# A change to a kernel

A Trainium2 kernel in raw Bass. Each change is traced through the code before it is run; then its result is given, and at the end why.

## The inputs

From the reference program:

~~~python
D_MODEL = 1024
BATCH = 1
SEQ = 128
DEPTH = 2
DEC_BATCH = 1
DEC_SEQ = 512
PAST_LEN = 128
GRID_W = 64
N_EVEN = (DEPTH + 1) // 2
N_ODD = DEPTH // 2
D_MIX = D_MODEL
D_A = D_MIX // 2
H_A = 4
DH_A = D_A // H_A
CHUNK = 128
D_RG = D_MIX // 2
H_RG = 8
BLK_RG = D_RG // H_RG
CONV_W = 4
RG_C = 8.0
HEAD_DIM = 64
N_HEADS = D_MIX // HEAD_DIM
N_KV = 4
GQA = N_HEADS // N_KV
WINDOW = 128
QBLK = 128
ROPE_BASE = 10000.0
D_FF = 4 * D_MODEL
N_MOD = 6
EPS = 1e-6
NEG_INF = -1e30
kernel_name = 'hybrid_dit_gmlp_rglru_swa_step'
~~~

The reference program's inputs, by name, type and shape:

~~~text
x_prompt: float32 [1, 128, 1024]
x_sample: float32 [1, 512, 1024]
c: float32 [1, 1024]
state_rglru: float32 [1, 1, 2, 512]
cache_k: float32 [1, 1, 128, 4, 64]
cache_v: float32 [1, 1, 128, 4, 64]
c_ctx: float32 [1024]
w_mod: float32 [2, 1024, 6144]
b_mod: float32 [2, 6144]
norm_mix_pre: float32 [2, 1024]
norm_mix_post: float32 [2, 1024]
norm_ffn_pre: float32 [2, 1024]
norm_ffn_post: float32 [2, 1024]
w_ffn_in: float32 [2, 1024, 4096]
w_ffn_out: float32 [2, 4096, 1024]
w_in_even: float32 [1, 1024, 2048]
w_out_even: float32 [1, 1024, 1024]
gmlp_norm: float32 [1, 512]
gmlp_ws: float32 [1, 4, 128, 128]
gmlp_bs: float32 [1, 4, 128]
rg_conv_w: float32 [1, 2, 4, 512]
rg_conv_b: float32 [1, 2, 512]
rg_wa: float32 [1, 2, 8, 64, 64]
rg_ba: float32 [1, 2, 512]
rg_wi: float32 [1, 2, 8, 64, 64]
rg_bi: float32 [1, 2, 512]
rg_lambda: float32 [1, 2, 512]
w_qkv: float32 [1, 1024, 1536]
w_out_odd: float32 [1, 1024, 1024]
attn_sink: float32 [1, 16]
~~~

## The kernel

This version passes the check below. Parts that the changes do not touch are left out, as marked.

~~~python
from contextlib import ExitStack
import numpy as np
import concourse.bass as bass
from concourse import mybir
P = 128
D = 1024
KD = D // P
TT = 5
TOK = TT * P
LAT = 4
FF = 4 * D
FC = FF // 512
HD = 64
NKV = 4
N_MOD = 6
RAWN = 2
RING = 6
AS = 6
EPS = 1e-6
AWAY = {(0, 4, 1, 0): "h_first", (0, 4, 1, 1): "h_second", (0, 5, 0, 1): "gates", (1, 5, 0, 1): "gates", (1, 4, 0, 0): "y_first", (1, 4, 0, 1): "gates", (1, 4, 1, 1): "y_second"}
G_MIX, G_FFN, CW, CB, BA, BI, LAM, ST, BS, NCOL = 0, 16, 32, 64, 72, 80, 88, 96, 104, 108
def schedule():
    loads, steps = [], []
    n = dict(block=0, a=0, b=0, m=0)
    def load(kind, **spec):
        blocks = 0 if kind == "mod" else 2
        if kind == "mod":
            spec["away"] = AWAY.get((spec["layer"], spec["c"], spec["half"], spec["kh"]))
        loads.append(dict(kind=kind, first=n["block"], blocks=blocks, m=n["m"], **spec))
        n["block"] += blocks
        return len(loads) - 1
    def step(kind, uses_a=0, uses_b=0, uses_m=0, frees=0, **spec):
        s = dict(kind=kind, a=n["a"], b=n["b"], m=n["m"], split=[], **spec)
        n["a"] += uses_a
        n["b"] += uses_b
        n["m"] += uses_m
        if frees:
            done = n.setdefault("freed", 0)
            s["split"] = list(range(done + RING, done + RING + frees))
            n["freed"] = done + frees
        s["frees"] = frees
        steps.append(s)
        return s
    pend = []
    def flush():
        if pend:
            kind, layer, c, half, k = pend.pop()
            step(kind, uses_m=1, layer=layer, c=c, half=half, n=k)
    cb, nread, nvec = [0], [0], [0]
    def mod(layer, c, half):
        flush()
        ld = load("mod", layer=layer, c=c, half=half, kh=0, n=nread[0], vec=None)
        load("mod", layer=layer, c=c, half=half, kh=1, n=nread[0], vec=None)
        step("mod", uses_m=1, layer=layer, c=c, half=half, ld=ld, n=cb[0])
        pend.append(("modfin", layer, c, half, cb[0]))
        cb[0] += 1
        nread[0] += 1
    def vec_load(layer, c, half):
        v = nvec[0]
        nvec[0] += 1
        ld = load("mod", layer=layer, c=c, half=half, kh=0, n=None, vec=v)
        load("mod", layer=layer, c=c, half=half, kh=1, n=None, vec=v)
        return dict(v=v, ld=ld, half=(layer, c, half))
    def vec_sum(vec):
        flush()
        step("vsum", uses_m=1, v=vec["v"], n=cb[0])
        pend.append(("vfin", *vec["half"], cb[0]))
        cb[0] += 1
    def apair(what, tile, src, col, part=None, ld=None, norm=0, kh=0):
        if ld is None:
            ld = load("acols", src=src, col=col)
        j = loads[ld]["first"]
        if part == 0:
            return step("A", uses_a=0, what=what, tile=tile, j=j, parts=(0,), fin=False, norm=norm, kh=kh), ld
        return step("A", uses_a=2, frees=2, what=what, tile=tile, j=j, parts=(1,) if part == 1 else (0, 1), fin=True, norm=norm, kh=kh), ld
    def bgroup(what, nb, t, j, ph=None):
        step("B", uses_b=1, frees=4 if t == TT - 1 else 0, what=what, nb=nb, t=t, j=j, ph=ph)
    def bhalf(src, nb, kh):
        return loads[load("bcols", src=src, col=512 * nb, kh=kh)]["first"]
    def bload(src, nb):
        j = bhalf(src, nb, 0)
        bhalf(src, nb, 1)
        return j
    tcount = [0]
    def P_(ph, t, parts=("post", "pre")):
        for part in parts:
            if (part == "post" and ph) or (part == "pre" and ph < 4):
                step(part, ph=ph, t=t, yb=n["b"] - 1)
                if part == "pre" and ph != 2 and (t < TT - 1 or not ph):
                    step("norm", ph=ph, t=t)
    def T_(ph, t, cut=True, groups=False):
        step("T", uses_m=0 if groups else 2, uses_b=2 if groups else 0, ph=ph, t=t, tm=n["m"], tb=n["b"] if groups else None, n=tcount[0])
        if cut:
            cut_()
    def cut_():
        of = next(s for s in reversed(steps) if s["kind"] == "T")
        step("cut", ph=of["ph"], t=of["t"], tm=of["tm"], tb=of["tb"], n=tcount[0])
        tcount[0] += 1
    def normed(ph, t):
        behind = 3 if ph == 2 else 2
        if t >= behind:
            T_(ph, t - behind, cut=False)
        P_(ph, t, ("post",))
        if t >= behind:
            cut_()
        P_(ph, t, ("pre",))
        if ph == 2 and t:
            step("norm", ph=ph, t=t - 1)
    def gate_out(layer, c, half):
        step("gout", q=gate_no(layer, c, half))
    def gate_in(layer, c, half):
        step("gin", q=gate_no(layer, c, half), layer=layer, c=c, half=half)
    def ffn(layer, fillers, ahead=None, vec=()):
        fill, vec = list(fillers), list(vec)
        ph = 1 if layer == 0 else 3
        def tiles(nt, part=None, ld=None):
            ld = apair("ffn", nt + 32 * layer, ("w1", layer), nt * P, part, ld, ph)[1]
            steps[-1]["by_rows"] = nt == 4 * FC - 2
            return ld
        ld = tiles(0, 0)
# ... lines 121 to 123 left out
        step("norm", ph=ph, t=TT - 1)
        cut_()
        later.update(a=n["a"], b=n["b"], m=n["m"])
        steps.append(later)
        T_(ph, TT - 1, groups=True)
        ahead_ld = load("acols", src=("w1", layer), col=2 * P)
        mod(*fill.pop(0))
        tiles(0, 1, ld)
        tiles(2, None, ahead_ld)
        for c in range(FC):
            if c + 1 < FC:
                tiles(4 * c + 4)
            l0 = load("w2", layer=layer, c=c, kh=0)
# ... lines 137 to 179 left out
    ld = load("acols", src=("w_in",), col=1536)
# ... lines 181 to 198 left out
    def rg(tile, d):
        step("rg", uses_a=2, tile=tile, d=d)
    def root(tile):
        step("root", tile=tile)
    fill = [(0, 2, 0), (0, 2, 1), (0, 3, 0), (0, 3, 1)]
    after = {("v", 0): [(rg, 0, 0)], ("v", 1): [(rg, 0, 1), (mod, *fill[0])], ("v", 2): [(root, 0)], ("v", 4): [(rg, 1, 0)],
             ("u", 0): [(rg, 1, 1), (step, "vroot"), (mod, *fill[1])], ("u", 1): [(root, 1)], ("u", 2): [(rg, 2, 0), (mod, *fill[2])],
             ("u", 3): [(rg, 2, 1)], ("u", 4): [(root, 2)]}
    for what, nb in (("v", 1), ("u", 0)):
# ... lines 208 to 216 left out
    ld = load("acols", src=("w_in",), col=1024)
# ... lines 218 to 240 left out
    for nb in (0, 1):
# ... lines 242 to 259 left out
    def unit(kind, i, **uses):
        step(kind, n=i, g=units[i][0], t=units[i][1], **uses)
    def turn(i, kts):
        step("TR", uses_m=1 if i < NKV else 0, n=i, g=units[i][0], t=units[i][1],
             kts=[kt for kt in kts if kt < len(key_tiles(units[i][1]))])
# ... lines 265 to 292 left out
    def keys_turned(t, group=None):
        k_read[t] = n["m"]
        step("kT", uses_m=1, t=t, group=group)
    for nb in (2, 0, 1):
# ... lines 297 to 333 left out
    for i in range(NKV, last + 1):
        around(i)
    def wout(nb, t, j, **spec):
        bgroup("wout", nb, t, j, ph=3)
        steps[-1].update(spec)
    j0 = bload(("w_out_odd",), 0)
    wout(0, 0, j0, pt=True)
# ... lines 341 to 343 left out
    wout(0, 1, j0, pt=True)
# ... lines 345 to 348 left out
    for nb in (0, 1):
# ... lines 350 to 355 left out
            if nb:
                normed(3, t)
    ffn(1, [(1, 5, 0), (1, 5, 1)])
    mod_step = {ld: i for i, s in enumerate(steps) if s["kind"] == "mod" for ld in (s["ld"], s["ld"] + 1)}
    mod_step.update({s["vec"][1] + s["vec"][2] // 2: i for i, s in enumerate(steps) if s.get("vec")})
    ring = [i for i, ld in enumerate(loads) if not ld.get("away")]
    owner = [i for i, ld in enumerate(loads) for _ in range(ld["blocks"])]
    pending = [(i, j) for i, s in enumerate(steps) for j in s["split"] if j < n["block"]]
    nused = 0
    for s in steps:
        s["split"], s["soon"] = [], {}
        if s["kind"] == "B" and s["frees"]:
            s["used"] = nused
            nused += 2
    groups = [i for i, s in enumerate(steps) if s["kind"] == "B"]
    behind = {i: k for i, k in zip(groups, groups[1:]) if steps[i]["what"] == steps[k]["what"]}
    at = 0
    last_qkv = [i for i, s in enumerate(steps) if s["kind"] == "B" and s["what"] == "qkv"][-1]
    last_turn = [i for i, s in enumerate(steps) if s["kind"] == "cut" and s["ph"] == 2][-2]
    last_g2 = [i for i, s in enumerate(steps) if s["kind"] == "G2" and s["layer"] == 0][-1]
    last_values = [i for i, s in enumerate(steps) if s["kind"] == "PV"][-1]
    first_gates = next(i for i, s in enumerate(steps) if s["kind"] == "A" and s["what"] == "gate")
    second_gates = [i for i, s in enumerate(steps) if s["kind"] == "A" and s["what"] == "gate"][1]
    fourth_out = [i for i, s in enumerate(steps) if s["kind"] == "B" and s["what"] == "wout"][3]
    last_inputs = [i for i, s in enumerate(steps) if s["kind"] == "rg"][-1]
    for i, j in pending:
        rank = [b for w, b in pending if w == i].index(j)
        place = last_inputs if i == first_gates else behind.get(i, i) if rank > 1 else i
        if i == last_qkv and rank > 1:
            place = last_values
        if i == last_g2 and rank > 1:
            place = last_turn
        if i == second_gates:
            place = fourth_out
        if steps[i]["kind"] == "B" and steps[i]["what"] == "wout" and steps[i]["nb"] and rank < 2:
            place = next(k for k in range(i, len(steps)) if steps[k]["kind"] == "cut" and steps[k]["t"] == TT - 1)
        at = max([at, place] + [mod_step[ld] for ld in ring[max(0, ring.index(owner[j]) - 9):max(0, ring.index(owner[j]) - (0 if loads[owner[j] - 1].get("away") else 1))] if ld in mod_step])
        steps[at]["split"].append((j, steps[i]))
# ... lines 394 to 396 left out
def gate_no(layer, c, half):
    return 4 * layer + 2 * (c == 5) + half
def key_tiles(t):
    if t == 0:
        return [0]
    return sorted([TT] + list(range(max(1, t - 1), min(LAT, t + 1) + 1)), key=key_slot)
def key_slot(k):
    return {0: 0, 1: 1, 2: 2, TT: 3, 3: 4, 4: 5}[k]
def mask_start(t):
    return {0: P, 1: 2 * P, 4: 4 * P}.get(t, 0)
def pv_steps(n):
    return sum(len(key_tiles(t)) for t in range(1, TT) for _ in range(NKV) if t * NKV + _ < n)
def hybrid_step(nc, A):
    f32, f32r, bf16 = mybir.dt.float32, mybir.dt.float32r, mybir.dt.bfloat16
    ALU, ACT, AX = mybir.AluOpType, mybir.ActivationFunctionType, mybir.AxisListType
    LOADS, STEPS = schedule()
    ctx = ExitStack()
    with ctx:
        def sb(name, shape, dt=f32):
            return ctx.enter_context(nc.sbuf_tensor(name, shape, dt))
        def alias(name, shape, dt=f32):
            with nc.sbuf_tensor(name, shape, dt) as t:
                return t
        def sem(name):
            return ctx.enter_context(nc.semaphore(name))
        X = sb("X", [P, TT, D])
        EARLY_H = alias("EARLY_H", [P, 2 * KD * TOK])
        HH = sb("HH", [P, KD, TOK], f32r)
        HL = sb("HL", [P, KD, TOK], f32r)
        WHF = alias("WHF", [P, RING * 1024])
        WH = sb("WH", [P, RING, 1024], f32r)
        WL = sb("WL", [P, RING, 1024], f32r)
        RAW = sb("RAW", [P, RAWN, 2048])
        MX = alias("MX", [P, 2 * AS * TOK])
        MXR = alias("MXR", [P, 2 * AS * TOK], f32r)
        AH = sb("AH", [P, AS, TOK], f32r)
        AL = sb("AL", [P, AS, TOK], f32r)
        ACCR = alias("ACCR", [P, TT, D], f32r)
        ACC = sb("ACC", [P, TT, D])
        GG = sb("GG", [P, 4, D])
        QS = alias("QS", [P, 2, 512], f32r)
        HF = sb("HF", [P, KD, P])
        PART = sb("PART", [P, 512])
        Q2B = sb("Q2B", [P, 512])
        GC = sb("GC", [P, 8, 2, 4])
        GCB = sb("GCB", [P, 2, 2, 2, 4])
        GCN = sb("GCN", [P, 2, 2, 2, 4])
        IDN = sb("IDN", [P, P])
        CC = sb("CC", [P, 2, KD])
        CSG = sb("CSG", [P, 2, KD])
        CL = sb("CL", [P, KD, 32])
        MODC = sb("MODC", [P, 2, 4, KD, 2])
        PC = sb("PC", [P, NCOL])
        BC = sb("BC", [P, 2, N_MOD * KD])
        STAT = sb("STAT", [P, TT, 6])
        YSQ = sb("YSQ", [P, TT, 2])
        EPSC = sb("EPSC", [P, 1])
        MARK = sb("MARK", [P, 1])
        LG = sb("LG", [P, 4, 8])
        NCL = sb("NCL", [P, 8])
        NS = sb("NS", [P, 8])
        SV = sb("SV", [P, TT, 3])
        AST = sb("AST", [P, 2, 6, 4])
        SINK = sb("SINK", [P, 16])
        NSINK = sb("NSINK", [P, 16])
        ONES = sb("ONES", [P, 32])
        PS = ctx.enter_context(nc.psum_tensor("PS", [P, 8, 512], f32))
        PSF = PS[:, :, :].rearrange("p b n -> p (b n)")
        U = ACC[:, :, 0:512]
        V = ACC[:, :, 512:1024]
        XR = MX[:, 0:2560].rearrange("p (j n) -> p j n", j=4)
        GT = MX[:, 2560:5120].rearrange("p (j n) -> p j n", j=4)
        BD = MX[:, 5120:7168].rearrange("p (w d j n) -> p w d j n", w=2, d=2, j=4)
        GMN = MX[:, 7168:7680]
        YBH, YBL = (MXR[:, c:c + 2560].rearrange("p (j n) -> p j n", j=4) for c in (0, 2560))
        YAH, YAL = ACCR[:, :, 512:1024], MXR[:, 5120:7680].rearrange("p (t n) -> p t n", t=TT)
        VSUM = [GG[:, 1 - i, :].rearrange("p (v n) -> p v n", v=2) for i in (0, 1)]
        GGF = GG[:, :, :].rearrange("p v n -> p (v n)")
        RG = [GGF[:, i * TOK:(i + 1) * TOK] for i in range(6)]
        RR, II, TH = RG[0:2], RG[2:4], RG[4:6]
        WST, WSR = HF[:, 0:4, :], HF[:, 4:8, :]
        SHEET, SHEET2 = HF[0:NCOL, 0, :], HF[0:2 * N_MOD * KD, 1, :]
        KH = AH[:, :, :].rearrange("p s n -> p (s n)")[:, 0:3072].rearrange("p (g n) -> p g n", g=NKV)
        KL = AL[:, :, :].rearrange("p s n -> p (s n)")[:, 0:3072].rearrange("p (g n) -> p g n", g=NKV)
        QK2 = GGF[:, 0:512]
        ROPE = GGF[:, 512:1024].rearrange("p (w t n) -> p w t n", w=2, t=LAT)
        KTOK = GGF[:, 1024:2048].rearrange("p (s n) -> p s n", s=4)
        Q2 = [PART[:, :], Q2B[:, :]]
        Z = GGF.rearrange("p (u h n) -> p u h n", u=2, h=4)
        XCB = sb("XCB", [P, 2 * TOK])
        XC = [XCB[:, i * TOK:(i + 1) * TOK] for i in range(2)]
        YG = XCB[:, 0:D]
        MASK = XCB[:, 0:896]
        PT_LOAD = next(i for i, ld in enumerate(LOADS) if ld.get("src") == ("w_out_odd",)) + 1
        LAST = TT * NKV - 1
        def weights_t(i, kt):
            if i < NKV:
                return ACC[:, 0, 512 * (i % 2):512 * (i % 2) + 512]
            if i == LAST and kt:
                return HF[:, 4 * (kt - 1):4 * kt, :].rearrange("p h n -> p (h n)")
            if i == LAST:
                return RAW[:, RAW_NO[PT_LOAD] % RAWN, 512 * 3:512 * 4]
            return RAW[:, RAW_NO[PT_LOAD] % RAWN, 512 * kt:512 * kt + 512]
        def vv(t):
            c = AS * TOK * (t // 3) + 3072 + 256 * (t % 3)
            return MX[:, c:c + 256]
        def k_tok(t):
            return KTOK[:, {0: 0, TT: 1}.get(t, 2 + t % 2), :]
        HALF_H = KD * TOK // 2
        EARLY = {2: MX[:, 0:2048], 3: MX[:, 2048:4096], 4: GGF[:, 0:2048],
                 5: EARLY_H[:, HALF_H:HALF_H + 2048], 6: EARLY_H[:, 3 * HALF_H:3 * HALF_H + 2048],
                 7: GGF[:, 2048:4096]}
        PLACES = dict(h_first=EARLY_H[:, 0:2048], h_second=EARLY_H[:, HALF_H:HALF_H + 2048], gates=GGF[:, 2048:4096],
                      y_first=ACC[:, 1:3, :].rearrange("p t n -> p (t n)"), y_second=ACC[:, 3:5, :].rearrange("p t n -> p (t n)"))
        EARLY.update({i: PLACES[ld["away"]] for i, ld in enumerate(LOADS) if ld.get("away")})
        RAW_NO = {ld: r for r, ld in enumerate(i for i in range(len(LOADS)) if i not in EARLY)}
        RAW_LD = sorted(RAW_NO)
        early_in = {i: sem(f"early_in{i}") for i in EARLY}
        raw_in = [sem(f"raw_in{i}") for i in range(RAWN)]
# ... lines 516 to 523 left out
        b_ready = [sem(f"b_ready{i}") for i in range(2)]
# ... lines 525 to 530 left out
        dve_done, act_done = sem("dve_done"), sem("act_done")
# ... lines 532 to 535 left out
        ysum, xsum, x_new, xn_ready, yg_ready = sem("ysum"), sem("xsum"), sem("x_new"), sem("xn_ready"), sem("yg_ready")
# ... lines 537 to 547 left out
        l1_in = [sem(f"l1_in{i}") for i in range(4)]
# ... lines 549 to 551 left out
        qk_ready, v_done = sem("qk_ready"), sem("v_done")
# ... lines 553 to 565 left out
        def upto(eng, pair, n):
            eng.wait_ge(pair[n % 2], n // 2 + 1)
        def input_ready(eng, n):
            for half in (0, 1):
                eng.wait_ge(h_lo[half], n)
        HEAD, TAIL = slice(0, 256), slice(256, TOK)
        LAST_TURNS = {s["t"]: s["m"] + 1 for s in STEPS if s["kind"] == "T" and s["ph"] == 2}
        LAST_GATES = [s["a"] + 1 for s in STEPS if s["kind"] == "A" and s["what"] == "gate"][-1]
        FIRST_OUT = next(s["b"] for s in STEPS if s["kind"] == "B" and s["what"] == "wout")
        EARLY_OUT = [s["b"] for s in STEPS if s.get("pt")]
        CHUNK_B = [s["b"] + 1 for s in STEPS if s["kind"] == "G2" and s["t"] == TT - 1]
        PV_M = [s["m"] for s in STEPS if s["kind"] == "PV"]
        KT_M = [s["m"] for s in STEPS if s["kind"] == "kT"][-1]
        SHEET_M = [s["m"] for s in STEPS if s["kind"] == "sheet"][0]
        PART_M = [s["m"] for s in STEPS if s["kind"] in ("modfin", "vfin")]
        MOD_M = [s["m"] for s in STEPS if s["kind"] in ("mod", "vsum")]
        VSUM_M = [s["m"] for s in STEPS if s["kind"] == "vsum"]
        YA_M = [s["m"] for s in STEPS if s["kind"] == "ya"]
        Q_M = [s["m"] for s in STEPS if s["kind"] == "Q"]
        TR_M = [s["m"] for s in STEPS if s["kind"] == "TR" and s["n"] < NKV]
        GATE_PART = [s["m"] for s in STEPS if s["kind"] == "modfin" and (s["layer"], s["c"]) == (1, 2)][-1]
        QKV_B = [s["b"] for s in STEPS if s["kind"] == "B" and s["what"] == "qkv"][-1]
        def xt_banks(t):
            return [PS[:, 2 * (t % 3) + q, :] for q in (0, 1)]
        def first_h(f):
            return ACC[:, :, P * f:P * f + P]
        def junk(ph):
            return XCB[:, 0:D] if ph == 0 or ph % 2 else GG[:, 0, :]
        OUT_LATE = LOADS[PT_LOAD + 1]["first"] % RING
        assert OUT_LATE + 2 <= RING
        ZX = WHF[:, 1024 * OUT_LATE:1024 * OUT_LATE + 2048].rearrange("p (h n) -> p h n", h=4)
        def weights_of(i):
            if i < NKV:
                return GGF[:, 2048 + 512 * i:2560 + 512 * i].rearrange("p (h n) -> p h n", h=4)
            return (Z[:, 0, :, :], ZX, Z[:, 1, :, :])[(i - NKV) % 3]
        def gate_of(tile):
            return (GT[:, 3, :], XR[:, 3, :], XC[0], XC[1])[tile]
        def step_done(eng, s):
            if s["kind"] == "A":
                upto(eng, a_ready, s["a"] + 1)
            elif s["kind"] == "B":
                upto(eng, b_ready, s["b"])
            elif s["kind"] == "G2":
                upto(eng, b_ready, s["b"] + 1)
# ... lines 610 to 626 left out
        def pt_bank(i, kt):
            if i >= LAST - 1:
                return PS[:, (3 * (i - LAST + 1) + kt) % 4, :]
            return PS[:, 4 + (pv_steps(i) + kt) % 2, :]
        def pt_copies(eng, copy, i, who, kts):
            for q, (unit, kt, by, _) in enumerate(PT_TILES):
                if unit == i and by == who and kt in kts:
                    upto(eng, pt_mm, q)
                    if i < LAST:
                        upto(eng, m_ready, PV_M[i - 1])
                    else:
                        eng.wait_ge(s_done, 4 * (LAST + 1))
                        upto(eng, m_ready, PV_M[LAST - NKV])
                    copy(weights_t(i, kt), pt_bank(i, kt)).then_inc(pt_ready[who], 1)
        def w_view(ld, b):
            place = raw(ld)
            k = LOADS[ld]["kind"]
            if k == "acols":
                return place.rearrange("p (k n) -> p k n", k=KD)[:, :, P * b:P * b + P]
            return place[:, 1024 * b:1024 * b + 1024]
        def ring_view(buf, ld, j):
            k = LOADS[ld]["kind"]
            if k == "acols":
                return buf[:, j % RING, :].rearrange("p (k n) -> p k n", k=KD)
            return buf[:, j % RING, :]
        BLOCK_LOAD = {}
        for i, ld in enumerate(LOADS):
            for b in range(ld["blocks"]):
                BLOCK_LOAD[ld["first"] + b] = (i, b)
        def raw_arrived(eng, ld):
            if ld in EARLY:
                eng.wait_ge(early_in[ld], 16)
            else:
                eng.wait_ge(raw_in[RAW_NO[ld] % RAWN], 16 * (RAW_NO[ld] // RAWN + 1))
# ... lines 661 to 678 left out
        def raw(i):
            return EARLY[i] if i in EARLY else RAW[:, RAW_NO[i] % RAWN, :]
        def raw_dst(i, ld):
            k = {"mod": 4, "w2": 2, "acols": KD, "bcols": 4}[ld["kind"]]
            return raw(i).rearrange("p (k n) -> p k n", k=k)
        def a_bank(a):
            base = 1024 * (a % 2) + 256
            return PSF[:, base:base + TOK]
        def m_bank(u):
            return PS[:, 6 + u % 2, :]
        def turned(s, q):
            if s["tb"] is None:
                return m_bank(s["tm"] + q), s["tm"] + q, m_ready, m_free
            return PS[:, 4 + (s["tb"] + q) % 2, :], s["tb"] + q, b_ready, b_free
        def in_bank(s):
            return s["t"] < 3 and s["ph"] % 2
        def first_rows_of(s):
            if in_bank(s):
                return m_bank(s["tm"]).rearrange("p (k n) -> p k n", k=4)
            return HF[:, 0:4, :]
        def modc(layer, c):
            return MODC[:, layer, {0: 0, 1: 1, 3: 2, 4: 3}[c], :, :]
        GATES = [nc.dram_tensor(f"gates{q}", (2, 512), f32).ap() for q in range(8)]
        block = ctx.enter_context(nc.Block())
        @block.sync
        def _(sp):
            for t in range(TT):
                rows = A["x_prompt"][0] if t == 0 else A["x_sample"][0, (t - 1) * P:t * P, :]
                sp.dma_start(X[:, t, :], rows).then_inc(x_in[t], 16)
            for i, ld in enumerate(LOADS):
                if i in EARLY:
                    place = ld.get("away")
                    if place in ("h_first", "h_second"):
                        upto(sp, a_ready, LAST_GATES)
                    elif place in ("y_first", "y_second"):
                        upto(sp, m_ready, LAST_TURNS[2 if place == "y_first" else 4])
                    elif place == "gates" and ld["c"] == 4:
                        sp.wait_ge(x_new, 2 * TT)
                    elif place == "gates" and ld["layer"] == 0:
                        upto(sp, b_ready, FIRST_OUT)
                    elif place == "gates":
                        upto(sp, pt_mm, pv_steps(LAST) - 1)
                    sp.dma_start(raw_dst(i, ld), dram_view(ld)).then_inc(early_in[i], 16)
                    continue
                if RAW_NO[i] >= RAWN:
                    old = LOADS[RAW_LD[RAW_NO[i] - RAWN]]
                    if old["kind"] == "mod" and old["vec"] is not None:
                        sp.wait_ge(vec_read, 4 * old["vec"] + 2 * old["kh"] + 2)
                    elif old["kind"] == "mod" and old["kh"] == 0:
                        sp.wait_ge(mod_read, old["n"] + 1)
                    elif old["kind"] == "mod":
                        upto(sp, m_ready, old["m"])
                    else:
                        sp.wait_ge(w_lo, old["first"] + 2)
                    if i == PT_LOAD + RAWN:
                        upto(sp, m_ready, PV_M[-1])
                sp.dma_start(raw_dst(i, ld), dram_view(ld)).then_inc(raw_in[RAW_NO[i] % RAWN], 16)
            for t in range(TT):
                sp.wait_ge(x_new, 3 * TT + t + 1)
                dst = A["y_prompt"][0] if t == 0 else A["y_sample"][0, (t - 1) * P:t * P, :]
                sp.dma_start(dst, X[:, t, :]).then_inc(stored, 16)
            sp.wait_ge(stored, 16 * (2 + TT))
            sp.wait_ge(k_out, 16)
        @block.scalar
        def _(act):
            own = [0]
            def link(ins):
                own[0] += 1
                ins.then_inc(act_done, 1)
                act.wait_ge(act_done, own[0])
# ... lines 749 to 757 left out
            act.dma_start(SINK[:, :], A["attn_sink"].broadcast_to([P, 16])).then_inc(const_in[9], 16)
            def split(s, soon=False):
                for j, freed_by in s["split"]:
                    if (j in s["soon"]) != soon:
                        continue
                    ld, b = BLOCK_LOAD[j]
                    raw_arrived(act, ld)
                    if soon:
                        act.wait_ge(w_used, s["soon"][j])
                    else:
                        step_done(act, freed_by)
                    nc.scalar.copy(ring_view(WH, ld, j), w_view(ld, b)).then_inc(w_hi, 1)
            for s in STEPS:
                k = s["kind"]
# ... lines 772 to 775 left out
                elif k == "gin":
# ... lines 777 to 781 left out
                    elif kind:
                        act.wait_ge(x_new, TT)
                    else:
                        act.wait_ge(h_sum, 4)
# ... lines 786 to 819 left out
                elif k == "pre":
                    ph, t = s["ph"], s["t"]
                    if ph:
                        act.wait_ge(x_new, (ph - 1) * TT + t + 1)
                    else:
                        act.wait_ge(x_in[t], 16)
                        act.wait_ge(consts_made, 4)
                    link(nc.scalar.activation(junk(ph), X[:, t, :], ACT.Square, accum_out=STAT[:, t, 3:4]))
                    nc.scalar.activation(STAT[:, t, 4:5], STAT[:, t, 3:4], ACT.Sqrt, scale=1.0 / D, bias=EPSC[:, :])\
                        .then_inc(xsum, 1)
                elif k == "xt":
                    act.wait_ge(xt_mm, s["t"] + 1)
                    nc.scalar.copy(ACC[:, s["t"], 512:1024], xt_banks(s["t"])[1]).then_inc(xt_hi, 1)
                elif k == "h0":
                    f = s["f"]
                    act.wait_ge(h0_mod, f + 1)
                    nc.scalar.copy(HH[:, f, :].rearrange("p (t n) -> p t n", t=TT), first_h(f)).then_inc(h0_hi, 1)
                elif k == "cut":
                    ph, t, n_ = s["ph"], s["t"], s["n"]
# ... lines 839 to 841 left out
                    if n_:
                        act.wait_ge(h_lo[1], n_)
                    act.wait_ge(mod_done, 2 * ph + 2)
                    upto(act, ready, u)
# ... lines 846 to 853 left out
                    else:
                        upto(act, free, u - 1)
                    nc.scalar.copy(HH[:, 0:4, cols], first_rows_of(s)).then_inc(h_hi, 1)
                    upto(act, free, u)
                    nc.scalar.copy(HH[:, 4:8, cols], HF[:, 4:8, :]).then_inc(h_hi, 1)
                elif k == "A" and s.get("by_rows"):
                    for i in (0, 1):
                        a, tile, n_ = s["a"] + i, s["tile"] + i, 2 * (s["tile"] // 32) + i
                        act.wait_ge(rows_mm, n_ + 1)
                        if i:
                            act.wait_ge(rows_sq, n_)
                        else:
                            act.wait_ge(sq_ready, tile)
                        nc.scalar.activation(XC[0][:, HEAD], a_bank(a)[:, HEAD], ACT.Relu).then_inc(rows_relu, 1)
                        slot, c = tile % AS, (tile - AS) // 4
                        act.wait_ge(rows_sq, n_ + 1)
                        upto(act, b_ready, CHUNK_B[c])
                        nc.scalar.copy(AH[:, slot, HEAD], XC[1][:, HEAD]).then_inc(rows_hi, 1)
                    for i in (0, 1):
                        a, tile = s["a"] + i, s["tile"] + i
# ... lines 874 to 876 left out
                        act.wait_ge(sq_ready, tile + 1)
                        nc.scalar.copy(AH[:, tile % AS, TAIL], XC[1][:, TAIL]).then_inc(a_hi, 1)
                elif k == "A" and s["fin"]:
                    if s["what"] == "xr" and s["tile"] == 2:
                        upto(act, m_ready, SHEET_M)
                        act.dma_start(WSR, A["gmlp_ws"][0].rearrange("h p q -> p h q")).then_inc(wst_in, 16)
                    for i in (0, 1):
                        a, tile = s["a"] + i, s["tile"] + i
                        act.wait_ge(a_ready[a % 2], a // 2 + 1)
                        if s["what"] == "xr":
                            nc.scalar.copy(XR[:, tile, :], a_bank(a)).then_inc(a_free[a % 2], 1)
                        elif s["what"] == "gate":
                            if tile == 1:
# ... lines 890 to 894 left out
                        else:
# ... lines 896 to 900 left out
                            if tile >= AS:
                                upto(act, b_ready, CHUNK_B[c])
                            nc.scalar.copy(AH[:, slot, :], XC[1]).then_inc(a_hi, 1)
                elif k == "ybh":
                    for tile in (s["tile"], s["tile"] + 1):
                        act.wait_ge(yb_made, tile + 1)
                        nc.scalar.copy(YBH[:, tile, :], GT[:, tile, :]).then_inc(yb_hi, 1)
                elif k == "rg":
                    j, d = s["tile"], s["d"]
# ... lines 910 to 929 left out
                elif k == "B":
# ... lines 931 to 933 left out
                    if s["what"] == "v":
                        act.wait_ge(b_ready[b % 2], b // 2 + 1)
                        nc.scalar.activation(V[:, s["t"], :], bank, ACT.Gelu_apprx_tanh).then_inc(b_free[b % 2], 1)
                        act.wait_ge(b_free[b % 2], b // 2 + 1)
                        link(nc.scalar.activation(U[:, s["t"], :], V[:, s["t"], :], ACT.Square, accum_out=SV[:, s["t"], 0:1]))
                    elif s["what"] == "wout":
                        t, nb = s["t"], s["nb"]
                        act.wait_ge(b_ready[b % 2], b // 2 + 1)
                        dst = STAT[:, t, 0:1] if nb else YSQ[:, t, 0:1]
                        scratch = PART[:, :] if s["ph"] == 3 and nb == 0 else junk(1)[:, 0:512]
                        nc.scalar.activation(scratch, bank, ACT.Square, accum_out=dst).then_inc(y_squared, 1)
                        act.wait_ge(y_squared, TT * (s["ph"] - 1) + TT * nb + t + 1)
                        if nb == 0:
                            link(nc.scalar.activation(YSQ[:, t, 1:2], YSQ[:, t, 0:1], ACT.Identity, scale=1.0 / D, bias=EPSC[:, :]))
                    elif s["what"] == "u":
                        act.wait_ge(b_ready[b % 2], b // 2 + 1)
                        nc.scalar.activation(U[:, s["t"], :], bank, ACT.Gelu_apprx_tanh).then_inc(b_free[b % 2], 1)
                    elif s["what"] == "qkv" and s["nb"] == 2:
                        act.wait_ge(b_ready[b % 2], b // 2 + 1)
                        nc.scalar.copy(vv(s["t"]), PS[:, 4 + b % 2, 256:512]).then_inc(v_done, 1)
                elif k == "l1in":
                    upto(act, b_ready, CHUNK_B[FC - 1])
                    act.wait_ge(x_new, 2 * TT)
                    for first, src, n_ in ((0, 4, 1), (1, 0, 3), (4, 3, 3)):
                        act.dma_start(MASK[:, P * first:P * (first + n_)], A["mask"][:, P * src:P * (src + n_)]).then_inc(l1_in[0], 16)
                    act.dma_start(ROPE, A["rope"].rearrange("p (w t n) -> p w t n", w=2, t=LAT)).then_inc(l1_in[1], 16)
                    act.dma_start(k_tok(TT), A["cache_k"][0, 0].rearrange("p g d -> p (g d)")).then_inc(l1_in[2], 16)
                    act.dma_start(vv(TT), A["cache_v"][0, 0].rearrange("p g d -> p (g d)")).then_inc(l1_in[3], 16)
                elif k == "vroot":
                    act.wait_ge(act_done, own[0])
                    nc.scalar.activation(SV[:, :, 1:2], SV[:, :, 0:1], ACT.Sqrt, scale=1.0 / 512, bias=EPSC[:, :]).then_inc(vs_ready, 1)
                elif k == "kT":
                    u, c = s["m"], P * key_slot(s["t"])
                    act.wait_ge(m_ready[u % 2], u // 2 + 1)
                    nc.scalar.copy(KH[:, :, c:c + P], m_bank(u).rearrange("p (g n) -> p g n", g=NKV)).then_inc(k_hi, 1)
                elif k == "kvout":
                    upto(act, b_free, s["group"])
                    act.dma_start(A["new_k"].rearrange("p g d -> p (g d)"), k_tok(0)).then_inc(k_out, 16)
                    act.wait_ge(v_done, 1)
                    act.dma_start(A["new_v"].rearrange("p g d -> p (g d)"), vv(0)).then_inc(stored, 16)
                elif k == "exps":
                    i, z = s["n"], s["n"] % 2
# ... lines 976 to 983 left out
                elif k == "TR" and s["n"] < NKV:
# ... lines 985 to 987 left out
                    if i > 1:
                        upto(act, m_ready, PV_M[i - 2])
                    nc.scalar.copy(weights_t(i, 0), m_bank(u)).then_inc(m_free[u % 2], 1)
                elif k == "TR":
                    if s["n"] == NKV:
                        act.wait_ge(w_lo, LOADS[PT_LOAD]["first"] + 2)
                    pt_copies(act, nc.scalar.copy, s["n"], 1, s["kts"])
                elif k == "PV":
# ... lines 996 to 1002 left out
        def _(pool):
            def query_split(i):
                g, t = i % NKV, i // NKV
                if i > 1:
                    upto(pool, m_ready, Q_M[i - 2])
                q = ACC[:, t, 256 * g:256 * g + 256].rearrange("p (h d) -> p h d", h=4)
                hi, lo = (Q2[i % 2].rearrange("p (h w d) -> p h w d", h=4, w=2)[:, :, w, :] for w in (0, 1))
                nc.gpsimd.tensor_copy(hi.bitcast(f32r), q).then_inc(q_hi, 1)
                pool.wait_ge(q_hi, i + 1)
                nc.gpsimd.tensor_tensor(lo, q, hi, ALU.subtract).then_inc(q_split, 1)
            for s in STEPS:
# ... lines 1014 to 1027 left out
                if k == "Q" and s["n"] < LAST:
                    g, t = (s["n"] + 1) % NKV, (s["n"] + 1) // NKV
                    if t:
                        pool.wait_ge(qk_ready, LAT * (1 + g // 2) + t)
                    query_split(s["n"] + 1)
                if k == "exps" and 3 in s["heads"]:
# ... lines 1034 to 1057 left out
        def _(dve):
            own = [0]
            V_ = nc.vector
            def link(ins):
                own[0] += 1
                ins.then_inc(dve_done, 1)
                dve.wait_ge(dve_done, own[0])
# ... lines 1065 to 1071 left out
            def scans(d, j):
                seg = lambda lo, hi: slice(lo, hi) if d == 0 else slice(hi - 1, lo - 1 if lo else None, -1)
                link(V_.tensor_tensor_scan(TH[d][:, seg(0, P)], RR[d][:, seg(0, P)], II[d][:, seg(0, P)], 0.0, ALU.mult, ALU.add))
                link(V_.tensor_tensor_scan(TH[d][:, seg(P, TOK)], RR[d][:, seg(P, TOK)], II[d][:, seg(P, TOK)],
                                           PC[:, ST + 4 * d + j:ST + 4 * d + j + 1], ALU.mult, ALU.add))
                end = P - 1 if d == 0 else 0
                V_.tensor_copy(NS[:, 4 * d + j:4 * d + j + 1], TH[d][:, end:end + 1]).then_inc(h_ready, 1)
            def remainder(i):
                u, g, t = PV_M[i], i % NKV, i // NKV
                dve.wait_ge(mix_hi, i + 1)
                cols = slice(t * P, t * P + P)
                V_.tensor_tensor(HL[:, 2 * g:2 * g + 2, cols], m_bank(u)[:, 0:256].rearrange("p (k n) -> p k n", k=2),
                                 HH[:, 2 * g:2 * g + 2, cols].bitcast(f32), ALU.subtract).then_inc(m_free[u % 2], 1)
# ... lines 1085 to 1101 left out
            def y_in_acc(s):
                if s["ph"] % 2:
                    upto(dve, b_free, s["yb"])
                    upto(dve, b_free, s["yb"] - TT)
                else:
                    upto(dve, b_free, s["yb"] - 1)
                    upto(dve, b_free, s["yb"])
# ... lines 1109 to 1240 left out
                    if s["what"] == "xr" and s["fin"] and s["tile"] == 2:
# ... lines 1242 to 1280 left out
                        upto(dve, a_free, s["of"] + tile - pair[0])
# ... lines 1282 to 1464 left out
        def _(pe):
            MM = nc.tensor.matmul
            TR = nc.tensor.transpose
            def split3(out, w, x, first, last):
                (wh, wl), (xh, xl) = w, x
                MM(out, wh, xh, start=first, stop=False)
                MM(out, wh, xl, start=False, stop=False)
                return MM(out, wl, xh, start=False, stop=last)
            def a_acquire(a):
                if a >= 2:
                    pe.wait_ge(a_free[a % 2], a // 2)
            def b_acquire(b):
                if b >= 2:
                    pe.wait_ge(b_free[b % 2], b // 2)
            def m_acquire(u):
                if u >= 2:
                    pe.wait_ge(m_free[u % 2], u // 2)
            RANGE = ((0, 256), (256, TOK))
            def first_rows(i, j, kts):
                wh = WH[:, j % RING, :].rearrange("p (k n) -> p k n", k=KD)
                wl = WL[:, j % RING, :].rearrange("p (k n) -> p k n", k=KD)
                for kt in kts:
                    pe.wait_ge(h0_lo, kt + 1)
                    for c0, c1 in RANGE:
                        ins = split3(a_bank(i)[:, c0:c1], (wh[:, kt, :], wl[:, kt, :]), (HH[:, kt, c0:c1], HL[:, kt, c0:c1]),
                                     kt == 0, kt == KD - 1)
                return ins
# ... lines 1492 to 1749 left out
                    def transposed(kt):
                        q = base + kt
                        if i == LAST - 1 or (i == LAST and kt == 0):
                            pe.wait_ge(z_ready, 4 * (LAST + 1))
                        elif i == LAST or q >= 2:
                            _, _, by, count = PT_TILES[q - (4 if i == LAST else 2)]
                            pe.wait_ge(pt_ready[by], count)
                        for h in range(4):
                            ins = TR(pt_bank(i, kt)[:, P * h:P * h + P], weights_of(i)[:, h, P * kt:P * kt + P], IDN[:, :])
                        ins.then_inc(pt_mm[q % 2], 1)
                    def values(kt, u):
                        if i < NKV:
                            upto(pe, m_free, TR_M[i])
                        else:
                            _, _, by, count = PT_TILES[base + kt]
                            pe.wait_ge(pt_ready[by], count)
                        pt = weights_t(i, kt).rearrange("p (a s n) -> p s a n", a=2, s=2)
                        for par in (0, 1):
                            ins = MM(PS[64 * par:64 * par + 64, 6 + u % 2, 0:256], vv(keys[kt])[:, HD * g:HD * g + HD],
                                     pt[:, par, :, :], start=(kt == 0), stop=(kt == len(keys) - 1))
                        return ins
# ... lines 1771 to 1789 left out
_W = ["x_prompt", "x_sample", "c", "cache_k", "cache_v", "c_ctx", "w_mod", "b_mod", "norm_mix_post", "norm_ffn_post",
# ... lines 1791 to 1800 left out
    mask = np.concatenate([zero, zero, nxt, zero, prev, zero, nxt], 1).astype(np.float32)
# ... lines 1802 to 1804 left out
    row, col = (pos // grid).astype(np.float32)[:, None] * inv, (pos % grid).astype(np.float32)[:, None] * inv
    cos = np.concatenate([np.cos(row), np.cos(row), np.cos(col), np.cos(col)], 1)
    sin = np.concatenate([-np.sin(row), np.sin(row), -np.sin(col), np.sin(col)], 1)
    rope = np.stack([cos, sin]).reshape(2, LAT, P, HD).transpose(2, 0, 1, 3).reshape(P, -1).astype(np.float32)
    return dict(ident=np.eye(P, dtype=np.float32), sel=sel, mask=mask, rope=np.ascontiguousarray(rope))
def kernel(**inputs):
# ... lines 1811 to 1820 left out
    A = {n: nc.dram_tensor(f"in_{n}", a.shape, mybir.dt.from_np(a.dtype), kind="ExternalInput").ap() for n, a in arrays.items()}
    for n, shape in outs.items():
        A[n] = nc.dram_tensor(f"out_{n}", shape, mybir.dt.float32, kind="ExternalOutput").ap()
# ... lines 1824 to 1829 left out
~~~

## The check

Each version is built for the chip and then run in the instruction-level simulator with its race detector on. The run must end, and the outputs must be finite and agree with the reference within bounds. A version can fail by a data race, a semaphore race, a deadlock, NaN or inf, wrong values, a read of memory that it has not written, or a refusal by the build. The simulator fills memory that was never written with NaN and refuses most reads of bytes that still belong to an earlier tile.

## Change 1, to the kernel above

~~~diff
--- before.py
+++ after.py
@@ -17,7 +17,7 @@
 RING = 6
 AS = 6
 EPS = 1e-6
-AWAY = {(0, 4, 1, 0): "h_first", (0, 4, 1, 1): "h_second", (0, 5, 0, 1): "gates", (1, 5, 0, 1): "gates", (1, 4, 0, 0): "y_first", (1, 4, 0, 1): "gates", (1, 4, 1, 1): "y_second"}
+AWAY = {(0, 4, 1, 0): "h_first", (0, 4, 1, 1): "h_second", (0, 5, 0, 1): "gates", (1, 5, 0, 1): "gates", (0, 5, 1, 0): "a_first", (0, 5, 1, 1): "a_second", (1, 5, 1, 0): "a_first", (1, 5, 1, 1): "a_second", (1, 4, 0, 0): "y_first", (1, 4, 0, 1): "gates", (1, 4, 1, 1): "y_second"}
 G_MIX, G_FFN, CW, CB, BA, BI, LAM, ST, BS, NCOL = 0, 16, 32, 64, 72, 80, 88, 96, 104, 108
 def schedule():
     loads, steps = [], []
@@ -55,6 +55,17 @@
         pend.append(("modfin", layer, c, half, cb[0]))
         cb[0] += 1
         nread[0] += 1
+    def mod_pair(one, two):
+        flush()
+        for layer, c, half in (one, two):
+            ld = load("mod", layer=layer, c=c, half=half, kh=0, n=nread[0], vec=None)
+            load("mod", layer=layer, c=c, half=half, kh=1, n=nread[0], vec=None)
+            step("mod", uses_m=1, layer=layer, c=c, half=half, ld=ld, n=cb[0])
+            pend.append(("modfin", layer, c, half, cb[0]))
+            cb[0] += 1
+            nread[0] += 1
+        kind, layer, c, half, k = pend.pop(0)
+        step(kind, uses_m=1, layer=layer, c=c, half=half, n=k)
     def vec_load(layer, c, half):
         v = nvec[0]
         nvec[0] += 1
@@ -98,10 +109,11 @@
         tcount[0] += 1
     def normed(ph, t):
         behind = 3 if ph == 2 else 2
+        early = ph == 2 and t == TT - 1
         if t >= behind:
-            T_(ph, t - behind, cut=False)
+            T_(ph, t - behind, cut=early)
         P_(ph, t, ("post",))
-        if t >= behind:
+        if t >= behind and not early:
             cut_()
         P_(ph, t, ("pre",))
         if ph == 2 and t:
@@ -127,7 +139,7 @@
         steps.append(later)
         T_(ph, TT - 1, groups=True)
         ahead_ld = load("acols", src=("w1", layer), col=2 * P)
-        mod(*fill.pop(0))
+        mod_pair(fill.pop(0), fill.pop(0))
         tiles(0, 1, ld)
         tiles(2, None, ahead_ld)
         for c in range(FC):
@@ -359,6 +371,7 @@
     mod_step = {ld: i for i, s in enumerate(steps) if s["kind"] == "mod" for ld in (s["ld"], s["ld"] + 1)}
     mod_step.update({s["vec"][1] + s["vec"][2] // 2: i for i, s in enumerate(steps) if s.get("vec")})
     ring = [i for i, ld in enumerate(loads) if not ld.get("away")]
+    third_pairs = [i for i, ld in enumerate(loads) if ld.get("src", ("",))[0] == "w1" and ld["col"] == 4 * P]
     owner = [i for i, ld in enumerate(loads) for _ in range(ld["blocks"])]
     pending = [(i, j) for i, s in enumerate(steps) for j in s["split"] if j < n["block"]]
     nused = 0
@@ -371,6 +384,7 @@
     behind = {i: k for i, k in zip(groups, groups[1:]) if steps[i]["what"] == steps[k]["what"]}
     at = 0
     last_qkv = [i for i, s in enumerate(steps) if s["kind"] == "B" and s["what"] == "qkv"][-1]
+    second_cut = [i for i, s in enumerate(steps) if s["kind"] == "cut" and s["ph"] == 2][1]
     last_turn = [i for i, s in enumerate(steps) if s["kind"] == "cut" and s["ph"] == 2][-2]
     last_g2 = [i for i, s in enumerate(steps) if s["kind"] == "G2" and s["layer"] == 0][-1]
     last_values = [i for i, s in enumerate(steps) if s["kind"] == "PV"][-1]
@@ -383,8 +397,10 @@
         place = last_inputs if i == first_gates else behind.get(i, i) if rank > 1 else i
         if i == last_qkv and rank > 1:
             place = last_values
-        if i == last_g2 and rank > 1:
-            place = last_turn
+        if owner[j] in third_pairs:
+            place = next(k for k, s in enumerate(steps) if s["kind"] == "A" and s["what"] == "ffn" and s["fin"] and s["j"] == j - j % 2 - 4)
+        if i == last_g2 and rank:
+            place = last_turn if rank > 1 else second_cut
         if i == second_gates:
             place = fourth_out
         if steps[i]["kind"] == "B" and steps[i]["what"] == "wout" and steps[i]["nb"] and rank < 2:
@@ -506,7 +522,8 @@
         EARLY = {2: MX[:, 0:2048], 3: MX[:, 2048:4096], 4: GGF[:, 0:2048],
                  5: EARLY_H[:, HALF_H:HALF_H + 2048], 6: EARLY_H[:, 3 * HALF_H:3 * HALF_H + 2048],
                  7: GGF[:, 2048:4096]}
-        PLACES = dict(h_first=EARLY_H[:, 0:2048], h_second=EARLY_H[:, HALF_H:HALF_H + 2048], gates=GGF[:, 2048:4096],
+        PLACES = dict(a_first=MX[:, 2 * TOK:2 * TOK + 2048], a_second=MX[:, (AS + 2) * TOK:(AS + 2) * TOK + 2048],
+                      h_first=EARLY_H[:, 0:2048], h_second=EARLY_H[:, HALF_H:HALF_H + 2048], gates=GGF[:, 2048:4096],
                       y_first=ACC[:, 1:3, :].rearrange("p t n -> p (t n)"), y_second=ACC[:, 3:5, :].rearrange("p t n -> p (t n)"))
         EARLY.update({i: PLACES[ld["away"]] for i, ld in enumerate(LOADS) if ld.get("away")})
         RAW_NO = {ld: r for r, ld in enumerate(i for i in range(len(LOADS)) if i not in EARLY)}
@@ -571,6 +588,7 @@
         HEAD, TAIL = slice(0, 256), slice(256, TOK)
         LAST_TURNS = {s["t"]: s["m"] + 1 for s in STEPS if s["kind"] == "T" and s["ph"] == 2}
         LAST_GATES = [s["a"] + 1 for s in STEPS if s["kind"] == "A" and s["what"] == "gate"][-1]
+        LAST_OUT = [[s["b"] for s in STEPS if s["kind"] == "B" and s["what"] == "wout" and s["ph"] == ph][-1] for ph in (1, 3)]
         FIRST_OUT = next(s["b"] for s in STEPS if s["kind"] == "B" and s["what"] == "wout")
         EARLY_OUT = [s["b"] for s in STEPS if s.get("pt")]
         CHUNK_B = [s["b"] + 1 for s in STEPS if s["kind"] == "G2" and s["t"] == TT - 1]
@@ -713,7 +731,16 @@
                     elif place in ("y_first", "y_second"):
                         upto(sp, m_ready, LAST_TURNS[2 if place == "y_first" else 4])
                     elif place == "gates" and ld["c"] == 4:
+                        upto(sp, b_ready, CHUNK_B[FC - 1])
                         sp.wait_ge(x_new, 2 * TT)
+                        sp.wait_ge(xsum, 3 * TT)
+                        for first, src, n_ in ((0, 4, 1), (1, 0, 3), (4, 3, 3)):
+                            sp.dma_start(MASK[:, P * first:P * (first + n_)], A["mask"][:, P * src:P * (src + n_)]).then_inc(l1_in[0], 16)
+                        sp.dma_start(ROPE, A["rope"].rearrange("p (w t n) -> p w t n", w=2, t=LAT)).then_inc(l1_in[1], 16)
+                        sp.dma_start(k_tok(TT), A["cache_k"][0, 0].rearrange("p g d -> p (g d)")).then_inc(l1_in[2], 16)
+                        sp.dma_start(vv(TT), A["cache_v"][0, 0].rearrange("p g d -> p (g d)")).then_inc(l1_in[3], 16)
+                    elif place in ("a_first", "a_second"):
+                        upto(sp, b_ready, LAST_OUT[ld["layer"]])
                     elif place == "gates" and ld["layer"] == 0:
                         upto(sp, b_ready, FIRST_OUT)
                     elif place == "gates":
@@ -948,17 +975,10 @@
                     elif s["what"] == "u":
                         act.wait_ge(b_ready[b % 2], b // 2 + 1)
                         nc.scalar.activation(U[:, s["t"], :], bank, ACT.Gelu_apprx_tanh).then_inc(b_free[b % 2], 1)
-                    elif s["what"] == "qkv" and s["nb"] == 2:
-                        act.wait_ge(b_ready[b % 2], b // 2 + 1)
-                        nc.scalar.copy(vv(s["t"]), PS[:, 4 + b % 2, 256:512]).then_inc(v_done, 1)
-                elif k == "l1in":
-                    upto(act, b_ready, CHUNK_B[FC - 1])
-                    act.wait_ge(x_new, 2 * TT)
-                    for first, src, n_ in ((0, 4, 1), (1, 0, 3), (4, 3, 3)):
-                        act.dma_start(MASK[:, P * first:P * (first + n_)], A["mask"][:, P * src:P * (src + n_)]).then_inc(l1_in[0], 16)
-                    act.dma_start(ROPE, A["rope"].rearrange("p (w t n) -> p w t n", w=2, t=LAT)).then_inc(l1_in[1], 16)
-                    act.dma_start(k_tok(TT), A["cache_k"][0, 0].rearrange("p g d -> p (g d)")).then_inc(l1_in[2], 16)
-                    act.dma_start(vv(TT), A["cache_v"][0, 0].rearrange("p g d -> p (g d)")).then_inc(l1_in[3], 16)
+                    elif s["what"] == "qkv" and s["nb"] == 2 and s["t"]:
+                        for of in (b - 1, b) if s["t"] == 1 else (b,):
+                            act.wait_ge(b_ready[of % 2], of // 2 + 1)
+                            nc.scalar.copy(vv(s["t"] - (b - of)), PS[:, 4 + of % 2, 256:512]).then_inc(v_done, 1)
                 elif k == "vroot":
                     act.wait_ge(act_done, own[0])
                     nc.scalar.activation(SV[:, :, 1:2], SV[:, :, 0:1], ACT.Sqrt, scale=1.0 / 512, bias=EPSC[:, :]).then_inc(vs_ready, 1)
~~~

### Trace

1. The hunks, in order.
 - `AWAY`: four entries, `a_first`/`a_second`, for (0,5,1,·) and (1,5,1,·).
 - `mod_pair`: two `mod` steps, then one `modfin`; m banks and `PART`.
 - `normed`: in phase 2 at t=4, the cut comes before `post`.
 - `ffn`: two fillers taken at once.
 - `third_pairs`, `second_cut`: later splits of WH/WL blocks.
 - `PLACES`: `a_first` is MX 1280..3328, `a_second` is MX 5120..7168.
 - `LAST_OUT`: last `wout` group per phase.
 - SP queue: `l1in` DMAs moved here with an added `xsum` wait; a wait for the new places.
 - ACT: V copies for t=0 and t=1 joined; the `l1in` branch removed.

2. Extents of the new places. TOK=640 and AS=6, so AH is MX 0..3840 and AL is 3840..7680. `a_first` covers AH slots 2 to 4 and the first 128 columns of slot 5; `a_second` covers the same part of AL. FFN tiles 0 and 1 write slots 0 and 1 (0..1280 and 3840..5120), so they are disjoint from both places. The view has 2048 columns, which `raw_dst` splits by k=4 for "mod". No new SBUF is allocated.

3. Can tile 2 overwrite an away block before its `mod` reads it? Step order is `mod_pair`, `tiles(0, 1, ld)`, `tiles(2, None, ahead_ld)`. The AH copy waits `sq_ready`, which follows tile 2's matmul. The Trainium skill's TensorE page states that matmuls start and complete in program order, so both `mod` matmuls are finished by then. Slot 2 is safe on that chain.

4. Is the place free when SP writes it? In layer 0 the old contents are YBH, YBL and YAL, operands of `wout`; `upto(sp, b_ready, LAST_OUT[ld["layer"]])` waits for the last group. LAST_OUT indexes phases (1, 3) by layers 0 and 1, correctly. The `wout` loads precede this load in SP order, so the wait can be met.

5. Layer 1: KH is 0..3072, KL is 3840..6912, vv(0) is 3072..3328 and vv(3) is 6912..7168. PE reads of K and V precede the last phase-3 `wout` group on PE. There is one more reader of vv(0): `act.dma_start(A["new_v"]..., vv(0)).then_inc(stored, 16)`. Does the SP write to `a_first` wait for it? Its branch has only the `b_ready` wait. The printed `stored` wait is at the end of SP.

6. In the old code, layer 1's tiles 4 and 5 already overwrite 3072..3328 through AH. A passing version therefore needs some order with that DMA, either in the lines left out or through an engine chain. If that order lies in the left-out part of the FFN's ACT branch, it comes later than the new load and would not cover it. If it lies earlier, it does. The printed lines do not settle this; the question remains the main exposure.

7. `mod_pair` and `PART`. Say the first mod has bank u, the second u+1, `modfin` u+2. PE issues all three without needing the second PART copy: `m_acquire(u+2)` needs only u freed. If the second PART write waits for the first `modfin`, that `modfin` is already reachable on PE. `flush` later pops the one remaining entry, since `pend.pop(0)` removed the older one. No cycle is visible; the handlers are in lines left out.

8. Fillers. Layer 1 passes two, so the list is empty after the pair. The later use of `fill` is in the left-out part of `ffn`, so whether it guards an empty list is not shown.

9. `third_pairs`. Consecutive `w1` loads use blocks f, f+2, then f+4 for column 4P, because mods take zero blocks. `j - j % 2 - 4` gives f, and the fin step of tiles 0 and 1 has `j=f`, so `next` finds it if no block load is among the left-out lines 121 to 123. Blocks f+4 and f+5 replace f-2 and f-1, released by the last `wout`, earlier than the new place. Tile 4 is their first reader, after tile 2. The delay is legal.

10. `second_cut`. The last layer-0 G2 releases blocks for qkv; rank 1 now splits at the cut of t=1. That cut needs T(2,1), issued in `normed(2, 4)` before any qkv group, so PE is not waiting on the split at that point. This one closes without a cycle.

11. Early cut. T(2,1) is followed by its cut, then `post` and `pre` of t=4. ACT waits `h_lo[1]`, `mod_done` and its bank; none is produced by post(4). `cut_` reads the latest T, which is still (2,1), and `tcount` advances once in either branch.

12. `l1in` on SP. Only (1,4,0,1) is both "gates" and c=4, so the DMAs run once: 48, 16, 16, 16 on the four semaphores, as before. The old waits on CHUNK_B and `x_new` 10 are kept. ACT's earlier `link` waits also protected ROPE (GGF 512..1024) from `junk(2)`, GG row 0. `pre` increments `xsum` once for each of phases 0 to 2 and five tiles, so 15 marks `pre(2,4)`; its link wait makes the Square complete first. That replaces the lost order.

13. Could SP reach these DMAs too late? (1,4,0,0), just before, waits T(2,2) through LAST_TURNS[2]. T(2,2) on PE needs T(2,1) cut and tile 2 normalised; neither needs rope. DVE stalling on t=1 rope does not block that transpose directly. Loads between are left out, so this rests on the visible chain.

14. V copies. At t=1, `of` takes b-1 then b, giving vv(0) and vv(1); t=2 to 4 copy their own, so `v_done` still totals 5. Banks b-1 and b have opposite parity, so PE can complete both before either copy. `kvout` waits `v_done` 1 on ACT; it must follow t=1 in the step list. Its place is in left-out lines, but its `group` wait and the key turn suggest a lag behind t=0.

15. Weighing. No printed line produces a certain cycle, wrong index or illegal operand. The riskiest access is the layer-1 `a_first` DMA over vv(0) while the `new_v` store may be in flight; PE readers are closed by `upto(sp, b_ready, LAST_OUT[ld["layer"]])`, and the store depends on an order that the passing code must already have. The forecast is a pass, with an SBUF data race as the most likely failure.

Verdict before the run: it passes the check (chance of passing: 57 in 100).

### Result

The version passed the check. It also gave the right result on a Trainium2 chip.

## Why change 1 passed

A near version failed with a data race:

~~~text
RaceCondition: Single-core race (core 0)
WRITE(GG) without proper synchronization with prior op WRITE(GG) which is Activation instruction #381, but this WRITE is only synchronized with Activation instructions through #380. The current op is SDMA packets on HWDGE queue of SP (qSPDynamicHW) engines 0,1,2,3,4,5,6,7,8,9,10,11,12,13,14,15 (#92 on engine 0).
Prior Instruction I-1235 : ACT Activation wait:S[x_new]>=10 out=[dt.float32@GG_set:[[4096, 128], [1, 1024]], dt.float32@STAT_set+27:[[30, 128], [1, 1]]] in=[dt.float32@X_set+4096:[[5120, 128], [1, 1024]], 0, 1, 0] func=ActivationFunctionType.Square  update:S[act_done]++1
[cut]
~~~

From that version to this one:

~~~diff
--- before.py
+++ after.py
@@ -734,4 +734,5 @@
                         upto(sp, b_ready, CHUNK_B[FC - 1])
                         sp.wait_ge(x_new, 2 * TT)
+                        sp.wait_ge(xsum, 3 * TT)
                         for first, src, n_ in ((0, 4, 1), (1, 0, 3), (4, 3, 3)):
                             sp.dma_start(MASK[:, P * first:P * (first + n_)], A["mask"][:, P * src:P * (src + n_)]).then_inc(l1_in[0], 16)
~~~

The easiest place to break was the move of the layer-1 constant loads from ACT to SP. `junk(2)` is `GG[:, 0, :]`, GGF columns 0 to 1023, and `ROPE` is GGF 512 to 1023, so the ROPE load overwrites scratch that ACT's Square writes in phase 2. On ACT, a preceding `link(...)` waits for that Square's `act_done`, so an `l1in` step placed after `pre(2,4)` in ACT's stream was ordered by it; the placement itself is not printed. SP has no such order.

The near version lacked only `sp.wait_ge(xsum, 3 * TT)`. Its message names I-1235, a Square waiting `x_new>=10` on X at +4096, which is phase 2, tile 4, against an SP DMA write to GG. SP's own `x_new` wait is also 10, so it releases when the Square may start, not when it has finished. The message does not name the DMA; from the extents it is likely ROPE, since `k_tok(TT)` is GGF 1280 to 1535.

The added wait needs 15 increments, five each from phases 0, 1 and 2. The last comes from the Sqrt that ACT issues after waiting for the tile-4 Square. The rule, from the code and the message, is that the DMA needs a wait on the prior writer's completion.

The trace in hindsight. Step 12 decided it: it found the GG overlap, counted 15 and saw that the link completes the Square first. Steps 2, 3 and 6 miscount layer 1: FFN tiles are numbered `nt + 32 * layer` and the printed slot (in the `by_rows` branch) is `tile % AS`, so slots 0 and 1 for the first pair hold only in layer 0. Layer 1's first pair, tiles 32 and 33, falls in slots 2 and 3, inside `a_first` and `a_second`; the order to rely on there is that its finishing step comes after `mod_pair`, which step 3 argued only for tile 2. By the same count, the tiles of step 6 that cover 3072..3328 in layer 1 are 34 and 35, the layer's third and fourth, not its tiles 4 and 5. Step 15 ranked `vv(0)` as riskiest, while the near run exposed GG; that `vv(0)` fault raised no report in the passing run, though the ordering line stays unprinted. Step 3 rested on unseen `mod` handlers. Steps 7, 8, 13 and 14 also leaned on left-out lines; the run showed no deadlock or build failure.

To carry over. When DMAs move from a compute engine's queue to SP, list the scratch writes that the old engine's order covered and check that SP waits for their completion, not merely for the signal that lets them start.
